# A change to a kernel

A Trainium2 kernel in Tile. Each change is traced through the code before it is run; then its result is given, and at the end why.

## The inputs

From the reference program:

~~~python
D_MODEL = 1024
BATCH = 1
SEQ = 512
DEPTH = 1
SSM_WIDTH = D_MODEL
SSM_GROUP = 16
SSM_GROUPS = SSM_WIDTH // SSM_GROUP
SSM_STATE = 64
SSM_CHUNK = 128
DT_MIN = 1e-3
DT_MAX = 1e-1
HEAD_DIM = 64
HEADS_PER_GROUP = D_MODEL // 128
DILATED_GROUPS = ((128, 1), (512, 4), (2048, 16))
N_DIL = len(DILATED_GROUPS)
ATTN_WIDTH = HEADS_PER_GROUP * HEAD_DIM
QKV_WIDTH = N_DIL * ATTN_WIDTH
ROPE_DIM = HEAD_DIM // 4
ROPE_THETA = 500000.0
Q_BLOCK = 128
NEG_INF = -1e30
EPS = 1e-6
SPLITS = (SSM_WIDTH, SSM_WIDTH, QKV_WIDTH, QKV_WIDTH, QKV_WIDTH, ATTN_WIDTH, D_MODEL, D_MODEL)
IN_WIDTH = sum(SPLITS)
kernel_name = "hybrid_s5_dilated_attn_gated_block"
~~~

The reference program's inputs, by name, type and shape:

~~~text
x: float32 [1, 512, 1024]
positions: int32 [1, 512]
norm_w: float32 [1, 1024]
w_in: float32 [1, 1024, 9216]
lam_re: float32 [1, 64, 64]
lam_im: float32 [1, 64, 64]
log_dt: float32 [1, 64]
b_re: float32 [1, 64, 64, 16]
b_im: float32 [1, 64, 64, 16]
c_re: float32 [1, 64, 16, 64]
c_im: float32 [1, 64, 16, 64]
d_skip: float32 [1, 1024]
w_glu: float32 [1, 1024, 1024]
q_norm_w: float32 [1, 3, 64]
k_norm_w: float32 [1, 3, 64]
w_ssm_out: float32 [1, 1024, 1024]
w_attn_out: float32 [1, 512, 1024]
w_o: float32 [1, 1024, 1024]
~~~

## The kernel

This version passes the check below. Parts that the changes do not touch are left out, as marked.

~~~python
import math
from contextlib import ExitStack, nullcontext
import numpy as np
import concourse.bass as bass
import concourse.tile as tile
from concourse import mybir
from concourse.masks import make_identity
from concourse._compat import with_exitstack
F32 = mybir.dt.float32
F32R = mybir.dt.float32r
I32 = mybir.dt.int32
AF = mybir.ActivationFunctionType
ALU = mybir.AluOpType
AX = mybir.AxisListType
PSUM = bass.MemoryType.PSUM
DRAM = bass.MemoryType.DRAM
P = 128
D = 1024
S = 512
KT = D // P
NB = S // P
G = 64
N = 64
Q = 16
T = 8
C = S // T
NJ = 8
NI = C // NJ
HD = 64
NP = 4
NG = 3
U0, ZS0, Q0, K0, V0, ZA0, RS0, RA0 = 0, 1024, 2048, 3584, 5120, 6656, 7168, 8192
EPS = 1e-6
BIG = 1e30
MAGIC = 12582912.0
# ... lines 36 to 38 left out
GELU_C = 0.7978845608028654
# ... lines 40 to 43 left out
PI_LO = float(np.nextafter(np.float32(math.pi), np.float32(0)))
INV_FREQ = [float(np.float32(np.float64(500000.0) ** np.float64(np.float32(-2.0 * i / 16.0)))) for i in range(8)]
@with_exitstack
def tile_hybrid_block(ctx: ExitStack, tc: tile.TileContext, x, positions, norm_w, w_in, lam_re, lam_im,
# ... lines 48 to 50 left out
    act, dve, pool, sp = nc.scalar, nc.vector, nc.gpsimd, nc.sync
    last = [None]
    in_order = [False]
    def follow():
        return tc.issue_after(last[0].ins) if in_order[0] else nullcontext()
    class pe:
        @staticmethod
        def matmul(*a, **k):
            with follow():
                last[0] = nc.tensor.matmul(*a, **k)
        @staticmethod
        def transpose(*a, **k):
            with follow():
                last[0] = nc.tensor.transpose(*a, **k)
    dbg = dbg or {}
    cst = ctx.enter_context(tc.tile_pool(name="cst", bufs=1))
    wp = ctx.enter_context(tc.tile_pool(name="wp", bufs=3))
    big = ctx.enter_context(tc.tile_pool(name="big", bufs=1))
    tmp = ctx.enter_context(tc.tile_pool(name="tmp", bufs=6))
    sml = ctx.enter_context(tc.tile_pool(name="sml", bufs=2))
    dram = ctx.enter_context(tc.tile_pool(name="dram", bufs=1, space=DRAM))
    psum = ctx.enter_context(tc.tile_pool(name="psum", bufs=1, space=PSUM))
    deal = {"p": [0, 1, 2], "g": [3, 4, 5, 6, 7]}
    dealt = {"p": 0, "g": 0}
    def ps_tile(kind, name):
        tags = deal[kind]
        dealt[kind] += 1
        return psum.tile([P, 512], F32, name=name, tag="b%d" % tags[dealt[kind] % len(tags)])
    scr_t = big.tile([P, 4096], F32, name="scr", tag="s4")
    scr_o = [0]
    def scr(shape, dtype=F32):
        n = int(np.prod(shape[1:]))
        o = scr_o[0]
        scr_o[0] += n
        assert scr_o[0] <= 4096
        v = scr_t[0:shape[0], o:o + n]
        if len(shape) == 3:
            v = v.rearrange("p (a b) -> p a b", b=shape[2])
        elif len(shape) == 4:
            v = v.rearrange("p (a b c) -> p a b c", b=shape[2], c=shape[3])
        return v if dtype == F32 else v.bitcast(dtype)
    def bank(name):
        return ps_tile("g", name)
    def pj_tile():
        return ps_tile("p", "pj")
    def t2k(name, dtype=F32):
        return tmp.tile([P, 512], dtype, name=name, tag="t2k")
    def split(hi, lo, src, scale=1.0, lo_eng=None):
        e = lo_eng or dve
        act.activation(hi, src, AF.Copy, scale=scale)
        if scale == 1.0:
            e.tensor_tensor(lo, src, hi.bitcast(F32), op=ALU.subtract)
        else:
            e.scalar_tensor_tensor(lo, src, scale, hi.bitcast(F32), op0=ALU.mult, op1=ALU.subtract)
    def rsqrt(y, v, shape, ta, tb, iters=3):
        dve.tensor_scalar(ta.bitcast(I32), v.bitcast(I32), 1, None, op0=ALU.logical_shift_right)
        dve.tensor_scalar(y.bitcast(I32), ta.bitcast(I32), -1.0, float(0x5F3759DF), op0=ALU.mult, op1=ALU.add)
        for _ in range(iters):
            dve.tensor_tensor(ta, y, y, op=ALU.mult)
            dve.scalar_tensor_tensor(tb, ta, -0.5, v, op0=ALU.mult, op1=ALU.mult)
            dve.scalar_tensor_tensor(y, tb, 1.5, y, op0=ALU.add, op1=ALU.mult)
    def mm3(o, lh, ll, rh, rl, first, last):
        pe.matmul(o, lh, rh, start=first, stop=False, skip_group_check=True)
        pe.matmul(o, lh, rl, start=False, stop=False, skip_group_check=True)
        pe.matmul(o, ll, rh, start=False, stop=last, skip_group_check=True)
    plan, loaded, look = [], [], 2
    n_ra = 2
    WARM = 38
    def call(at, i):
        for n, f in at:
            if n == i:
                f()
    def section(w, k0, k1, *cols):
        return [w[0][k0 * P:k1 * P, c:c + n] for c, n in cols]
    def cm_spec(w, c0, kts=KT):
        return (section(w, 0, kts, (c0, P)), kts, P)
    def wide_spec(w, *cols):
        return [(section(w, 2 * h, 2 * h + 2, *cols), 2, 512) for h in range(4)]
    for c in range(KT):
        plan.append(cm_spec(w_in, U0 + c * P))
    def head(base, g, hp):
        return (base + g * 512 + hp * P, P)
    order = [("za", c) for c in range(NP)] + [("zs", c) for c in range(KT)] + [("v0", 0), ("v", 0)]
    order += [("rs", c) for c in range(KT)]
    for kind, c in order:
        if kind == "v":
            plan += wide_spec(w_in, head(Q0, 2, 0), head(K0, 2, 0), head(V0, 1, 0), head(V0, 2, 0))
        else:
            plan.append(cm_spec(w_in, {"za": ZA0, "zs": ZS0, "rs": RS0, "ra": RA0, "v0": V0}[kind] + c * P))
    for c in range(KT):
        plan.append(cm_spec(w_glu, c * P))
    for c in range(KT):
        plan.append(cm_spec(w_ssm_out, c * P))
    for hp in range(NP):
        plan += wide_spec(w_in, head(Q0, 0, hp), head(K0, 0, hp), head(Q0, 1, hp), head(K0, 1, hp))
        if hp == 0:
            plan += [cm_spec(w_in, RA0 + c * P) for c in range(n_ra + 1)]
        else:
            plan += wide_spec(w_in, head(Q0, 2, hp), head(K0, 2, hp), head(V0, 1, hp), head(V0, 2, hp))
            plan.append(cm_spec(w_in, V0 + hp * P))
    for c in range(n_ra + 1, KT):
        plan.append(cm_spec(w_in, RA0 + c * P))
    for c in range(KT // 2):
        plan.append((section(w_attn_out, 0, NP, (c * 256, 256)), NP, 256))
    for c in range(2):
        plan += wide_spec(w_o, (c * 512, 512))
    taken = [0]
    def prefetch(n):
        while len(loaded) < min(n, len(plan)):
            loaded.append(load_w(len(loaded)))
    def get_w():
        i = taken[0]
        taken[0] += 1
        prefetch(i + 1 + look)
        return loaded[i]
    raws_in = {}
    last_act = [None]
    def fetch_w(i, raw=None):
        srcs, kts, cols = plan[i]
        if raw is None:
            raw = wp.tile([P, kts, cols], F32, name="w_raw", tag="w_raw", bufs=2)
        w = cols // len(srcs)
        for n, s in enumerate(srcs):
            sp.dma_start(raw[:, :, n * w:(n + 1) * w], s.rearrange("(k p) c -> p k c", p=P))
        raws_in[i] = raw
    def queued_after(ins):
        return tc.issue_after(ins) if ins else nullcontext()
    def load_split(i, n):
        raw = raws_in.pop(i)
        _, kts, cols = plan[i]
        hi = wp.tile([P, kts, cols], F32R, name="w_hi", tag="w_hi")
        lo = wp.tile([P, kts, cols], F32R, name="w_lo", tag="w_lo")
        loaded.append((hi, lo))
        part = [slice(m * kts // n, (m + 1) * kts // n) for m in range(n)]
        def low(m):
            on_dve(lambda: dve.tensor_tensor(lo[:, part[m]], raw[:, part[m]], hi[:, part[m]].bitcast(F32),
                                             op=ALU.subtract))
        for p in part:
            on_act(lambda: act.activation(hi[:, p], raw[:, p], AF.Copy))
        return low
    last_dve = [None]
    def on_act(f):
        with queued_after(last_act[0]):
            last_act[0] = f().ins
    def on_dve(f):
        with queued_after(last_dve[0]):
            last_dve[0] = f().ins
    def load_w(i, hi_behind=None, lo_behind=None):
        if i not in raws_in:
            fetch_w(i)
        raw = raws_in.pop(i)
        _, kts, cols = plan[i]
        hi = wp.tile([P, kts, cols], F32R, name="w_hi", tag="w_hi")
        lo = wp.tile([P, kts, cols], F32R, name="w_lo", tag="w_lo")
        with queued_after(hi_behind):
            last_act[0] = act.activation(hi, raw, AF.Copy).ins
        with queued_after(lo_behind):
            dve.tensor_tensor(lo, raw, hi.bitcast(F32), op=ALU.subtract)
        return hi, lo
    def cm_unit(rh, rl, kts=KT, ps=None, at=()):
        hi, lo = get_w()
        if ps is None:
            ps = pj_tile()
        for k in range(kts):
            if k % 2 == 0:
                call(at, k // 2)
            mm3(ps, hi[:, k], lo[:, k], rh[:, k], rl[:, k], k == 0, k == kts - 1)
        return ps
    ident = cst.tile([P, P], F32, name="ident")
    make_identity(nc, ident)
    nw8 = big.tile([KT, P], F32, name="nw8", tag="s7a")
    lr = scr([G, N])
    li = scr([G, N])
    dt = scr([G, 1])
    eps_t = scr([P, 1])
    dve.memset(eps_t, EPS)
    root = scr([P, NB])
    nwc = cst.tile([P, KT], F32, name="nwc")
    wcol = cst.tile([P, NG, 2], F32, name="wcol")
    room = cst.tile([P, 80], F32, name="room")
    pool.memset(room[:, 0:1], 0.0)
    hT_hi = cst.tile([P, KT, S], F32R, name="hT_hi")
    hT_lo = cst.tile([P, KT, S], F32R, name="hT_lo")
    x_all = big.tile([P, NB, D], F32, name="x_all", tag="s3")
    x_t = [x_all[:, r] for r in range(NB)]
    xv = x[0].rearrange("(i r) d -> r i d", r=NB)
    act.dma_start(x_t[1], xv[1])
    act.dma_start(nw8, norm_w[0].rearrange("(k p) -> k p", p=P))
    on_act(lambda: act.activation(root[:, 0:1], eps_t, AF.Sqrt))
    in_order[0] = True
    warm = bank("warm")
    def warming(n):
        for i in range(n):
            pe.transpose(warm[:, 128 * (i % 4):128 * (i % 4) + 128], ident, ident)
    last[0] = nc.tensor.transpose(warm[:, 0:128], ident, ident)
    warming(WARM)
    nps = bank("nps")
    pe.transpose(nps[:, 0:KT], nw8, ident[:KT, :KT])
    w_early = big.tile([P, 4, KT, P], F32, name="w_early", tag="s2")
    sp.dma_start(x_t[0], xv[0])
    fetch_w(0)
    for r in (2, 3):
        sp.dma_start(x_t[r], xv[r])
        fetch_w(r - 1, w_early[:, 0] if r == 3 else None)
    sp.dma_start(dt, log_dt.rearrange("o g -> g o"))
    sp.dma_start(lr, lam_re[0])
    sp.dma_start(li, lam_im[0])
    ss = scr([P, NB])
    rst = scr([P, NB])
    ra_ = scr([P, NB])
    hv = scr([P, NB])
    junk = big.tile([P, D], F32, name="junk", tag="s6a")
    junk2 = big.tile([P, D], F32, name="junk2", tag="s6b")
    def square(r):
        on_act(lambda: act.activation(junk, x_t[r], AF.Square, accum_out=ss[:, r:r + 1]))
    def square_dve(r):
        on_dve(lambda: dve.tensor_tensor_reduce(junk2, x_t[r], x_t[r], 1.0, 0.0, ALU.mult, ALU.add, ss[:, r:r + 1]))
    def inverse_rms(h):
        w = slice(2 * h, 2 * h + 2)
        on_act(lambda: act.activation(root[:, w], ss[:, w], AF.Sqrt, scale=1.0 / D, bias=eps_t))
        on_dve(lambda: dve.tensor_scalar(hv[:, w], ss[:, w], -0.5 / D, -0.5 * EPS, op0=ALU.mult, op1=ALU.add))
        on_dve(lambda: dve.reciprocal(rst[:, w], root[:, w]))
        on_dve(lambda: dve.tensor_tensor(ra_[:, w], rst[:, w], rst[:, w], op=ALU.mult))
        on_dve(lambda: dve.tensor_tensor(ra_[:, w], ra_[:, w], hv[:, w], op=ALU.mult))
        on_dve(lambda: dve.scalar_tensor_tensor(rst[:, w], ra_[:, w], 1.5, rst[:, w], op0=ALU.add, op1=ALU.mult))
    def scale_act(r, c0=0, c1=D):
        o = x_t[r][:, c0:c1]
        on_act(lambda: act.activation(o, o, AF.Copy, scale=rst[:, r:r + 1]))
    def scale_dve(r, c0, c1):
        o = x_t[r][:, c0:c1]
        on_dve(lambda: dve.tensor_scalar(o, o, rst[:, r:r + 1], None, op0=ALU.mult))
    slot = [(0, 0), (1, 0), (2, 0), (3, 0), (4, 0), (2, 1), (3, 1), (4, 1)]
    def h_turn(h, halves):
        banks = [bank("hps") for _ in range(5)]
        hps = [banks[b][:, 256 * i:256 * i + 256] for b, i in slot]
        for ks in ((range(4), range(4, KT)) if halves else (range(KT),)):
            for r in range(2):
                for kk in ks:
                    pe.transpose(hps[kk][:, r * P:(r + 1) * P], x_t[2 * h + r][:, kk * P:(kk + 1) * P], ident)
        return hps
    def h_split(h, hps, lows=()):
        t = slice(256 * h, 256 * h + 256)
        for kk in range(KT):
            w = nwc[:, kk:kk + 1]
            on_act(lambda: act.activation(hT_hi[:, kk, t], hps[kk], AF.Copy, scale=w))
            call(lows, kk)
            on_dve(lambda: dve.scalar_tensor_tensor(hT_lo[:, kk, t], hps[kk], w, hT_hi[:, kk, t].bitcast(F32),
                                                    op0=ALU.mult, op1=ALU.subtract))
    def first_pass(i, h, passes):
        t = slice(256 * h, 256 * h + 256)
        hi, lo = loaded[i]
        for k, n in passes:
            pe.matmul(first_ps[i][:, t], (hi, hi, lo)[n][:, k], (hT_hi, hT_lo, hT_hi)[n][:, k, t], start=(k, n) == (0, 0),
                      stop=(k, n) == passes[-1], skip_group_check=True)
    by_k = [(k, n) for k in range(KT) for n in (0, 2, 1)]
    early_part, late_part = [(k, n) for k in range(KT) for n in (0, 1)], [(k, 2) for k in range(KT)]
    first_ps = [pj_tile() for _ in range(3)]
    half = D // 2
    square(0)
    square_dve(1)
    inverse_rms(0)
    scale_dve(0, 0, half)
    scale_dve(1, 0, half)
    scale_dve(0, half, D)
    on_dve(lambda: dve.tensor_copy(nwc, nps[:, 0:KT]))
    low = load_split(0, 2)
    scale_act(1, half, D)
    hps = h_turn(0, True)
    low(0)
    h_split(0, hps, [(3, lambda: low(1))])
    low = load_split(1, 1)
    low(0)
    square(2)
    square_dve(3)
    first_pass(0, 0, by_k)
    first_pass(1, 0, early_part + late_part)
    low = load_split(2, 1)
    inverse_rms(1)
    scale_act(2)
    scale_dve(3, 0, half)
    scale_dve(3, half, D)
    scaled = last_dve[0]
    low(0)
    first_pass(2, 0, early_part)
    hps = h_turn(1, False)
    h_split(1, hps)
    hi_done = last_act[0]
    first_pass(2, 0, late_part)
    if "hT" in dbg:
        sp.dma_start(dbg["hT"], hT_hi.bitcast(F32).rearrange("p k s -> p (k s)"))
    ud = dram.tile([8, Q, 8, T, C], F32, name="ud")
    def load_u(j, Uj=None):
        if Uj is None:
            Uj = t2k("Uj")
        sp.dma_start(Uj, ud[j].rearrange("q g s c -> s q g c"))
        return Uj.rearrange("p (g c) -> p g c", g=8)
    coefs = [None]
    def coef(dst, p0, a1, a2, n0, n1, t, eng):
        n, ng = n1 - n0, dst.shape[1]
        sh = [P, ng, n, Q]
        gs = slice(p0, p0 + ng)
        ar = AT[:, 0, gs, n0:n1].unsqueeze(3).broadcast_to(sh)
        ai = AT[:, 1, gs, n0:n1].unsqueeze(3).broadcast_to(sh)
        tv = t[:, 0:ng * n * Q].rearrange("p (g k q) -> p g k q", g=ng, k=n)
        dve.tensor_tensor(dst, a1.unsqueeze(2).broadcast_to(sh), ar, op=ALU.mult)
        eng.tensor_tensor(tv, a2.unsqueeze(2).broadcast_to(sh), ai, op=ALU.mult)
        coefs[0] = dve.tensor_tensor(dst, dst, tv, op=ALU.add).ins
    copied = []
    def u_unit(j, at=(), ps=None):
        if ps is None:
            ps = cm_unit(hT_hi, hT_lo, at=at)
        uT = t2k("uT")
        copied.append(act.copy(uT.rearrange("p (h r i j) -> p r j i h", h=2, r=4, i=NI),
                               ps.rearrange("p (r j i h) -> p r j i h", r=4, h=2, i=NI)).ins)
        sp.dma_start(ud[j].rearrange("q g s c -> g q (s c)"), uT)
    def w_unit(j):
        ba = ab[j % 2][:, 0:8 * T * Q].rearrange("p (a g k q) -> p a g k q", a=2, g=4, k=T)
        p4 = slice(4 * j, 4 * j + 4)
        for a in range(2):
            coef(ba[:, a], 4 * j, BB[:, 1 + a, p4], BB[:, a, p4], 1, T + 1, ab[2][:, 512 * a:], dve)
        W = big.tile([P, 8, P], F32, name="W", tag=("s6a", "s6b")[j % 2])
        for h in range(2):
            ps = bank("wps")
            for g in range(4):
                pe.transpose(ps[:, g * P:(g + 1) * P], ba[:, h, g].rearrange("p k q -> p (k q)"), ident)
            act.copy(W[:, 4 * h:4 * h + 4].rearrange("p g n -> p (g n)"), ps)
        return W
    sza = cst.tile([P, NP, S], F32, name="sza")
    early = {}
    Xs = Xsv = None
    W0, K0B, V0B, Y0 = 16, 49, 74, 88
    def x_unit(j, W):
        Uj = early.pop(j) if j in early else load_u(j)
        ps = bank("xps")
        pv = ps.rearrange("p (a g c) -> p a g c", a=2, g=4)
        for g in range(4):
            for a in range(2):
                for h in range(2):
                    pe.matmul(pv[64 * h:64 * h + 64, a, g, :], W[:, 4 * a + g, 64 * h:64 * h + 64], Uj[:, 2 * g + h, :],
                              start=True, stop=True, skip_group_check=True)
        for a in range(2):
            act.copy(Xsv[:, a, 4 * j:4 * j + 4, NJ:C], pv[:, a, :, 0:C - NJ])
            act.copy(Xsv[:, a, 4 * j:4 * j + 4, 0:NJ], pv[:, a, :, C - NJ:C])
    for i in range(3):
        fetch_w(3 + i, w_early[:, 1 + i])
    for i in range(3):
        first_pass(i, 1, by_k)
    for j in range(3):
        get_w()
        u_unit(j, ps=first_ps[j])
    for j in range(3):
        early[j] = load_u(j, sza[:, j])
    def exp_exact(dst, src, shape, pfx):
        k = scr(shape)
        r = scr(shape)
        m = scr(shape)
        pw2 = scr(shape, I32)
        xs = scr(shape)
        dve.tensor_scalar(m, src, -86.8, None, op0=ALU.is_ge)
        dve.tensor_scalar(xs, src, -86.8, 89.0, op0=ALU.max, op1=ALU.min)
        dve.tensor_scalar(k, xs, LOG2E, MAGIC, op0=ALU.mult, op1=ALU.add)
        dve.tensor_scalar(k, k, MAGIC, None, op0=ALU.subtract)
        dve.scalar_tensor_tensor(r, k, -LN2_HI, xs, op0=ALU.mult, op1=ALU.add)
        dve.scalar_tensor_tensor(r, k, -LN2_LO, r, op0=ALU.mult, op1=ALU.add)
        dve.tensor_scalar(pw2, k, 126.0, 8388608.0, op0=ALU.add, op1=ALU.mult)
# ... lines 416 to 448 left out
    pw = big.tile([G, 2, 9, N], F32, name="pw", tag="s7a")
# ... lines 450 to 468 left out
    H = G // 2
    AT = cst.tile([P, 2, H, 9], F32, name="AT")
    fT = cst.tile([P, 2, H], F32, name="fT")
# ... lines 472 to 474 left out
    A4 = cst.tile([P, 2, 2, H], F32, name="A4")
    dd = big.tile([P, 4096], F32, name="dd", tag="s1")
    D1 = dd[:, 0:1024].rearrange("p (a g q) -> p a g q", a=2, g=H)
    BB = dd[:, 2560:4096].rearrange("p (a g q) -> p a g q", a=3, g=H)
# ... lines 479 to 483 left out
    abt = big.tile([P, 4096], F32, name="ab", tag="s5")
# ... lines 485 to 487 left out
    def f_turn():
        pf = bank("ftp")
        for i, k in enumerate((8, 0)):
            for a in range(2):
                for h in range(2):
                    o = (2 * i + a) * H
                    pe.matmul(pf[64 * h:64 * h + 64, o:o + H], pw[:, a, k], idg[:, h], start=True, stop=True,
                              skip_group_check=True)
        act.copy(fT.rearrange("p a g -> p (a g)"), pf[:, 0:2 * H])
        act.copy(AT[:, :, :, T - 1], pf[:, 2 * H:4 * H].rearrange("p (a g) -> p a g", a=2))
# ... lines 498 to 502 left out
        tv = big.tile([P, 2, H, 4], F32, name="tv", tag="s7b")
# ... lines 504 to 518 left out
    def w_next(j):
        Ws[j] = w_unit(j)
        if j not in early:
            early[j] = load_u(j)
    def x_pair(i):
        for j in (2 * i, 2 * i + 1):
            x_unit(j, Ws.pop(j))
    gd = dram.tile([2, KT, P, S], F32, name="gd")
    def gate_tile():
        return tmp.tile([P, 512], F32, name="th", tag="th", bufs=2)
    def silu2(dst, ps):
        th = gate_tile()
        act.activation(th, ps, AF.Tanh, scale=0.5)
        dve.scalar_tensor_tensor(dst, th, 1.0, ps, op0=ALU.add, op1=ALU.mult)
    def za_unit(c, at=()):
        ps = cm_unit(hT_hi, hT_lo, at=at)
        silu2(sza[:, c], ps)
    def zs_unit(c, at=()):
        ps = cm_unit(hT_hi, hT_lo, at=at)
        z = t2k("z")
        silu2(z, ps)
        sp.dma_start(gd[0, c], z)
    def rs_unit(c, at=()):
        ps = cm_unit(hT_hi, hT_lo, at=at)
        th = gate_tile()
        act.activation(th, ps, AF.Tanh, scale=0.5)
        sp.dma_start(gd[1, c], th)
    rad = dram.tile([KT, P, S], F32, name="rad")
    def ra_unit(c, at=()):
        ps = cm_unit(hT_hi, hT_lo, at=at)
        th = gate_tile() if c <= n_ra else t2k("th")
        act.activation(th, ps, AF.Tanh, scale=0.5)
        sp.dma_start(rad[c], th)
    colt = scr([P, P])
    pool.iota(colt, pattern=[[1, 4], [4, 32]], base=0, channel_multiplier=0, allow_small_or_imprecise_dtypes=True)
    rowt = scr([P, 1])
    jk = scr([P, P])
    dve.tensor_tensor_reduce(jk, colt, ident, 1.0, 0.0, ALU.mult, ALU.add, rowt)
    maskA = cst.tile([P, 2, P], F32, name="maskA")
    dve.tensor_scalar(maskA[:, 0], colt, rowt, BIG, op0=ALU.is_lt, op1=ALU.mult)
    dve.tensor_scalar(maskA[:, 1], colt, rowt, BIG, op0=ALU.is_gt, op1=ALU.mult)
    maskB = cst.tile([P, 2, P], F32, name="maskB")
# ... lines 561 to 570 left out
    maskB_f = maskB.rearrange("p a k -> p (a k)")
    def wide_granule(th, tl, at=(), halved=False):
        pss = [pj_tile() for _ in range(NB)] + ([bank("pj")] if halved else [])
        for kq in range(4):
            hi, lo = get_w()
            for r in range(NB):
                call(at, 4 * kq + r)
                parts = [(pss[r], slice(0, 512))]
                if halved and r == NB - 1:
                    parts = [(pss[r], slice(0, 256)), (pss[NB], slice(256, 512))]
                for ps, c in parts:
                    for k in range(2):
# ... lines 583 to 586 left out
    def v0_unit(hp, V, at=()):
        ps = cm_unit(hT_hi, hT_lo, at=at)
        vt = t2k("vt")
        act.copy(vt.rearrange("p (b r j) -> p r b j", r=4, b=4), ps.rearrange("p (r b j) -> p r b j", r=4, b=4))
        def finish():
            pt = bank("vtp")
            for b in range(NB):
                pe.transpose(pt[:, b * P:(b + 1) * P], vt[:, b * P:(b + 1) * P], ident)
            act.copy(V[:, 0].rearrange("p b c -> p (b c)"), pt)
        return finish
    qd = dram.tile([2, P, 512], F32, name="qd")
    def qv_granule(V, at=()):
        few = dict(deal)
        deal.update(p=[0, 1, 2, 3], g=[4, 5, 6, 7])
        pss = wide_granule(hT_hi, hT_lo, at)
        deal.update(few)
        for b in range(2):
            qs = t2k("qs")
            for i in range(2):
                r = 2 * b + i
                act.copy(qs[:, 256 * i:256 * i + 256], pss[r][:, 0:256])
                act.copy(V[:, 1:3, r], pss[r][:, 256:512].rearrange("p (g c) -> p g c", g=2))
            sp.dma_start(qd[b], qs)
    def new_v():
        return big.tile([P, NG, NB, P], F32, name="V", tag="s6a")
    scn = big.tile([P, 4096], F32, name="scn", tag="s3")
    A4x = scn[:, 0:1024].rearrange("p (o a m) -> p o a m", o=2, a=2)
    tas = [scn[:, 1024 * i:1024 * i + 1024].rearrange("p (o a m) -> p o a m", o=2, a=2) for i in (1, 2)]
    E = scn[:, 3072:3584].rearrange("p (a m) -> p a m", a=2)
    pwx = scn[:, 3584:3840].rearrange("p (k a g) -> p k a g", k=4, a=2)
    A64 = scn[:, 3840:3968].rearrange("p (o a g) -> p o a g", o=2, a=2)
    n_ta = [0]
    H = G // 2
    def scan_tables():
        dve.tensor_copy(A4x.rearrange("p o a m -> p (o a) m").rearrange("p x (g j) -> p (x g) j", j=NJ),
                        A4.rearrange("p o a g -> p (o a g)").unsqueeze(2).broadcast_to([P, 4 * H, NJ]))
        for k in range(3):
            re, im = (A4[:, 0, 0], A4[:, 1, 0]) if k == 0 else (pwx[:, k - 1, 0], pwx[:, k - 1, 1])
            t = pwx[:, 3]
            dve.tensor_tensor(t[:, 0], re, re, op=ALU.mult)
            dve.tensor_tensor(t[:, 1], im, im, op=ALU.mult)
            dve.tensor_tensor(pwx[:, k, 0], t[:, 0], t[:, 1], op=ALU.subtract)
            dve.scalar_tensor_tensor(pwx[:, k, 1], re, 2.0, im, op0=ALU.mult, op1=ALU.mult)
        for i in range(2):
            dve.tensor_copy(A64[:, i, i], pwx[:, 2, 0])
        dve.tensor_copy(A64[:, 1, 0], pwx[:, 2, 1])
        dve.tensor_scalar(A64[:, 0, 1], pwx[:, 2, 1], -1.0, None, op0=ALU.mult)
    def step(dst, prev, x):
        ta = tas[n_ta[0] % 2]
        n_ta[0] += 1
        sh = [P, 2, 2 * H, NJ]
        dve.tensor_tensor(ta.rearrange("p o a (g j) -> p o (a g) j", j=NJ),
                          prev.rearrange("p a g j -> p (a g) j").unsqueeze(1).broadcast_to(sh),
                          A4x.rearrange("p o a (g j) -> p o (a g) j", j=NJ), op=ALU.mult)
        tv = ta.rearrange("p o a (g j) -> p o a g j", j=NJ)
        dve.tensor_tensor(dst, x, tv[:, :, 0], op=ALU.add)
        done[0] = dve.tensor_tensor(dst, dst, tv[:, :, 1], op=ALU.add).ins
    done = [None]
    Ev = E.rearrange("p a (g j) -> p a g j", j=NJ)
    def run_end(i):
        step(Ev, Xs[:, :, :, 1] if i == 1 else Ev, Xs[:, :, :, (i + 1) % NI])
    def run_carry(j):
        t = tas[0][:, :, :, 0:H]
        dve.tensor_tensor(t, Ev[:, :, :, j - 1].unsqueeze(1).broadcast_to([P, 2, 2, H]), A64, op=ALU.mult)
        cur = Ev[:, :, :, j]
        for i in range(2):
            dve.tensor_tensor(cur, cur, t[:, :, i], op=ALU.add)
    def run_first():
        S0 = Xs[:, :, :, 0]
        dve.tensor_copy(S0[:, :, :, 1:NJ], Ev[:, :, :, 0:NJ - 1])
        dve.memset(S0[:, :, :, 0:1], 0.0)
    def tables_last():
        with tc.issue_after(coefs[0]):
            scan_tables()
    scan_work = []
    scan_work += [lambda i=i: run_end(i) for i in range(1, NI)]
    scan_work += [lambda j=j: run_carry(j) for j in range(1, NJ)]
    scan_work += [run_first]
    scan_work += [lambda i=i: step(Xs[:, :, :, i], Xs[:, :, :, i - 1], Xs[:, :, :, i]) for i in range(1, NI)]
    V = new_v()
    fin = []
    def filler(kind, c, at):
        if kind == "v0":
            fin.append(v0_unit(0, V, at))
        elif kind == "v":
            qv_granule(V, at)
        else:
            {"u": u_unit, "za": za_unit, "zs": zs_unit, "rs": rs_unit}[kind](c, at=at)
    Mb = [dd[:, o:o + 1024].rearrange("p (g k) -> p g k", g=8) for o in (0, 1024, 2048)]
    def c_load(j):
        cn = cns[j] = sml.tile([P, P], F32, name="cn")
        for i, c in enumerate((c_im, c_re)):
            cv = c[0, 8 * j:8 * j + 8].rearrange("(m two) p n -> two m p n", two=2)
            for h in range(2):
                sp.dma_start(cn[64 * i:64 * i + 64, 64 * h:64 * h + 64], cv[h])
    def d_load(j):
        dg = dgs[j] = sml.tile([Q, 8, Q], F32, name="dg", bufs=3)
        sp.dma_start(dg.rearrange("q g p -> q (g p)"), d_skip[0:1, j * P:(j + 1) * P].to_broadcast([Q, P]))
        pool.tensor_tensor(dg, dg, ident[0:Q, 0:Q].unsqueeze(1).broadcast_to([Q, 8, Q]), op=ALU.mult)
    def ca_turn(j):
        ps = bank("cps")
        pe.transpose(ps[:, 0:P], cns.pop(j), ident)
        p3 = sml.tile([P, 3, 4, Q], F32, name="p3", bufs=3)
        p3f = p3.rearrange("p a g q -> p (a g q)")
        act.copy(p3f[:, 0:64], ps[:, 64:128])
        act.activation(p3f[:, 64:192], ps[:, 0:128], AF.Copy, scale=-1.0)
        p3s[j] = p3
    def ca_coef(j):
        p3 = p3s.pop(j)
        ca = ab[j % 3].rearrange("p (a g k q) -> p a g k q", a=2, g=4, k=9)
        for a in range(2):
            coef(ca[:, a], 4 * j, p3[:, a], p3[:, a + 1], 0, 9, abt[:, 3 * nca:], dve)
        cas[j] = ca
    def m_unit(j, ca, dg):
        kt = big.tile([Q, 8, T, Q], F32, name="kt", tag=("s7a", "s7b")[j % 2])
        ps = [bank("kps") for _ in range(2)]
        for c in range(2):
            for m in range(4):
                for h in range(2):
                    sl = slice(64 * h, 64 * h + 64)
                    pe.matmul(ps[h][32 * m:32 * m + Q, 0:P], BB[sl, 1 + c, 4 * j + m, :], ca[sl, c, m, 1:9, :],
                              start=c == 0, stop=c == 1, skip_group_check=True, tile_position=(64 * h, 32 * m))
        for m in range(4):
            for h in range(2):
                act.copy(kt[:, 2 * m + h].rearrange("q k p -> q (k p)"), ps[h][32 * m:32 * m + Q, 0:P])
        pool.tensor_tensor(kt[:, :, T - 1, :], kt[:, :, T - 1, :], dg, op=ALU.add)
        M = Mb[j % 3]
        for t in range(T):
            pool.dma_start(M[Q * t:Q * t + Q, :, 0:P - Q * t], kt[:, :, t:].rearrange("q g k p -> q g (k p)"))
        return M
    def y_unit(j, ca, M, Uj):
        ysb = t2k("ysb").rearrange("c (t m) -> c t m", t=4)
        ps = [bank("yps") for _ in range(2)]
        def o(m, h, f):
            return ps[h][64 - 64 * f:128 - 64 * f, m * C:(m + 1) * C]
        for m in range(4):
            for h in range(2):
                for f in range(2):
                    pe.matmul(o(m, h, f), Uj[:, 2 * m + h, :], M[:, 2 * m + h, 64 * f:64 * f + 64], start=m == 0, stop=False,
                              skip_group_check=True)
        for m in range(4):
            for a in range(2):
                for f in range(2):
                    for h in range(2):
                        sl = slice(64 * h, 64 * h + 64)
                        pe.matmul(o(m, h, f), Xsv[sl, a, 4 * j + m], ca[sl, a, m, 4 * f:4 * f + 4, :], start=False,
                                  stop=a == 1, skip_group_check=True)
        yv = ysb.rearrange("c t (m two q) -> c two m t q", two=2, q=Q)
        for h in range(2):
            act.copy(yv[:, h], ps[h][:, 0:256].rearrange("c (m t q) -> c m t q", m=4, t=4))
        return ysb
    def g_turn(ysb):
        yT = bank("yT")
        for r in range(NB):
            pe.transpose(yT[:, r * P:(r + 1) * P], ysb[:, NB - 1 - r], ident)
        yv = yT.rearrange("p (r h i j) -> p r j i h", h=2, r=4, i=NI)
        s = t2k("gs")
        sv = s.rearrange("p (r j i h) -> p r j i h", r=4, h=2, i=NI)
        act.copy(sv, yv)
        return s
    def gelu(j, s, gT_hi, gT_lo):
        q = t2k("gq")
        act.activation(q, s, AF.Square, scale=math.sqrt(0.044715))
        dve.scalar_tensor_tensor(q, q, 1.0, s, op0=ALU.add, op1=ALU.mult)
        act.activation(q, q, AF.Tanh, scale=GELU_C)
        dve.scalar_tensor_tensor(q, q, 1.0, s, op0=ALU.add, op1=ALU.mult)
        split(gT_hi[:, j], gT_lo[:, j], q, scale=0.5)
    cns, p3s, cas, dgs, Ms, Us, ysbs = {}, {}, {}, {}, {}, {}, {}
    uss = big.tile([P, 2 * 512], F32, name="uss", tag="s6b")
    def make_m(j):
        Ms[j] = m_unit(j, cas[j], dgs.pop(j))
    def load_us(j):
        Us[j] = load_u(j, uss[:, 512 * (j % 2):512 * (j % 2) + 512])
    def clear_m():
        for M in Mb:
            pool.memset(M, 0.0)
    gTs = []
    def y_turn(j):
        if j == 0:
            gTs.append(big.tile([P, KT, S], F32R, name="gT_hi", tag="s3"))
            gTs.append(big.tile([P, KT, S], F32R, name="gT_lo", tag="s4"))
        return g_turn(ysbs.pop(j))
    def chunk(j):
        ysbs[j] = y_unit(j, cas[j], Ms.pop(j), Us.pop(j))
        if j + 3 < 8:
            ca_coef(j + 3)
        if j + 2 < 8:
            make_m(j + 2)
        if j > 0:
            s = y_turn(j - 1)
        else:
            turn_next(0)
        if j + 2 < 8:
            load_us(j + 2)
        if j > 0:
            gelu(j - 1, s, *gTs)
        if j + 4 < 8:
            d_load(j + 4)
    def turn_next(j):
        ca_turn(j + 4)
        if j + 6 < 8:
            c_load(j + 6)
    def behind_scan(j):
        with tc.issue_after(done[0]):
            ca_coef(j)
    def scanning(i, n):
        for f in scan_work[i * len(scan_work) // n:(i + 1) * len(scan_work) // n]:
            f()
    def begin_x():
        nonlocal Xs, Xsv
        Xs = big.tile([P, 2, G // 2, NI, NJ], F32, name="Xs", tag="s2")
        Xsv = Xs.rearrange("p a g i j -> p a g (i j)")
    events = [(3, begin_x), (6, lambda: early.update({3: load_u(3, sza[:, 3])})), (5, f_turn)]
    events += [(W0 + 5 + 6 * i, lambda i=i: x_pair(i)) for i in range(4)]
    events += [(W0 + 3 * j - (j == 2), lambda j=j: w_next(j)) for j in range(8)]
    events += [(W0 + 24, clear_m), (K0B, lambda: make_m(0)), (K0B, lambda: make_m(1))]
    for j in range(4):
        events += [((W0 + 11, W0 + 17, W0 + 23, K0B)[j], lambda j=j: ca_turn(j)),
                   ((W0 + 7, W0 + 8, W0 + 12, K0B)[j], lambda j=j: d_load(j))]
        if j < 3:
            events.append(((W0 + 25, W0 + 25, Y0)[j], lambda j=j: ca_coef(j) if j < 2 else behind_scan(j)))
    events += [((W0 + 7, W0 + 8, W0 + 12, W0 + 18, W0 + 24, K0B)[j], lambda j=j: c_load(j)) for j in range(6)]
    events += [(Y0 + (11 * j + 1) // 3 + 2, lambda j=j: turn_next(j)) for j in range(1, 4)]
    events += [(W0 + 16, tables_last)]
    events += [(W0 + 26 + 4 * i, lambda i=i: scanning(i, 11)) for i in range(11)]
    events += [(V0B, lambda: fin.pop()()), (Y0 - 10, lambda: load_us(0)), (Y0 - 10, lambda: load_us(1))]
    events += [(Y0 + (11 * j + 1) // 3, lambda j=j: chunk(j)) for j in range(8)] + [(Y0 + 28, lambda: gelu(7, y_turn(7), *gTs))]
    events = sorted(enumerate(events), key=lambda e: (e[1][0], e[0]))
    events = [e for _, e in events]
    b0 = 0
    for kind, c in [("u", j) for j in range(3, 8)] + order:
        n = 16 if kind == "v" else 4
        filler(kind, c, [(b - b0, f) for b, f in events if b0 <= b < b0 + n])
        b0 += n
    for b, f in events:
        assert b < b0
    gT_hi, gT_lo = gTs
    if "gT" in dbg:
        sp.dma_start(dbg["gT"], gT_hi.bitcast(F32).rearrange("p k s -> p (k s)"))
    def new_raw(i):
        return big.tile([P, NB, 256], F32, name="qraw", tag=("s7a", "s7b")[i])
    def qk_norm(gs, raws, sq):
        n = 4 * len(gs)
        v = sml.tile([P, 32], F32, name="qv", bufs=1)[:, 0:NB * n]
        rstd = sml.tile([P, 32], F32, name="qrstd", bufs=1)[:, 0:NB * n]
        qa = sml.tile([P, 32], F32, name="qa", bufs=1)[:, 0:NB * n]
        qb = sml.tile([P, 32], F32, name="qb", bufs=1)[:, 0:NB * n]
        dve.tensor_scalar(v.rearrange("p (r h) -> p r h", r=NB), sq, 1.0 / HD, EPS, op0=ALU.mult, op1=ALU.add)
        rsqrt(rstd, v, [P, NB * n], qa, qb)
        rs = rstd.rearrange("p (r h) -> p r h", r=NB)
        for i, (g, raw) in enumerate(zip(gs, raws)):
            rv = raw.rearrange("p r (h d) -> p r h d", h=4)
            dve.tensor_tensor(rv, rv, rs[:, :, 4 * i:4 * i + 4].unsqueeze(3).broadcast_to([P, NB, 4, HD]), op=ALU.mult)
            t1 = sml.tile([P, NB * 2, 2, 16], F32, name="rt1", bufs=1)
            t2 = sml.tile([P, NB * 2, 2, 16], F32, name="rt2", bufs=1)
# ... lines 842 to 850 left out
    def qk_turn(g, raw, QT, KA, KB, turned=(0, 1)):
        for a in turned:
            ps = bank("qtp")
            pn = ps.rearrange("p (b r j) -> p r b j", r=4, b=4)
            for r in range(NB):
                o = pn[:, r] if g == 0 else ps[:, r * P:(r + 1) * P]
                pe.transpose(o, raw[:, r, a * P:(a + 1) * P], ident)
            if a == 0 or g == 0:
                parts = [(slice(0, P), QT[0][:, g], QT[1][:, g]) if a == 0 else (slice(0, P), KA[0], KA[1])]
            else:
                parts = [(slice(64 * h, 64 * h + 64), KB[0][64 * h:64 * h + 64, g - 1, h],
                          KB[1][64 * h:64 * h + 64, g - 1, h]) for h in range(2)]
            for sl, hi, lo in parts:
                w = wcol[sl, g, a:a + 1]
                act.activation(hi, ps[sl], AF.Copy, scale=w)
                dve.scalar_tensor_tensor(lo, ps[sl], w, hi.bitcast(F32), op0=ALU.mult, op1=ALU.subtract)
    def squares(sq, src):
        n = src.shape[1]
        s = t2k("qsq")
        act.activation(s[:, 0:n], src, AF.Square)
        sv = s[:, 0:n]
        sv = sv.rearrange("p (h d) -> p h d", d=HD) if len(sq.shape) == 2 else sv.rearrange("p (r h d) -> p r h d", r=2, d=HD)
        dve.tensor_reduce(sq, sv, AX.X, ALU.add)
    def qk_first(at=()):
        pss = wide_granule(hT_hi, hT_lo, at)
        raws = [new_raw(0), new_raw(1)]
        sq = sml.tile([P, NB, 8], F32, name="ssq")
        for r in range(NB):
            for i in range(2):
                act.copy(raws[i][:, r], pss[r][:, 256 * i:256 * i + 256])
            squares(sq[:, r], pss[r])
        qk_norm((0, 1), raws, sq)
        return raws
    def qk_second(at):
        pss = wide_granule(hT_hi, hT_lo, at)
        raw = new_raw(0)
        V = new_v()
        sq = sml.tile([P, NB, 8], F32, name="ssq")[:, :, 0:4]
        for r in range(NB):
            act.copy(raw[:, r], pss[r][:, 0:256])
            squares(sq[:, r], pss[r][:, 0:256])
            act.copy(V[:, 1:3, r], pss[r][:, 256:512].rearrange("p (g c) -> p g c", g=2))
        qk_norm((2,), [raw], sq)
        return raw, V
    def qk_third():
        raw = ptb[:, 0:2].rearrange("p a (b c) -> p (a b) c", c=256)
        for b in range(2):
            sp.dma_start(ptb[:, b], qd[b])
        sq = sml.tile([P, NB, 8], F32, name="ssq")[:, :, 0:4]
        for b in range(2):
            squares(sq[:, 2 * b:2 * b + 2], ptb[:, b])
        qk_norm((2,), [raw], sq)
        return raw
    Pts, sts = {}, {}
    def soft(hp, h, kind, b, src):
        n0 = P if kind == 0 and b == 0 else 0
        st = sts[hp]
        o = Pts[hp][:, h, kind, b, n0:256]
        nm = st[:, kind, 0, h, b:b + 1]
        dve.tensor_tensor_reduce(o, src[:, n0:256], (maskA_f, maskB_f)[kind][:, n0:256], 1.0, 3.0e38,
                                 ALU.add, ALU.min, nm)
        act.activation(o, o, AF.Exp, bias=nm, scale=-1.0, accum_out=st[:, kind, 1, h, b:b + 1])
    def new_scores(hp):
        if hp not in Pts:
            Pts[hp] = big.tile([P, 2, 2, NB, 256], F32, name="Pt", tag="s3")
            sts[hp] = sml.tile([P, 2, 2, 2, NB], F32, name="st")
    def dilated(hp, bs, QT, KA, KB):
        new_scores(hp)
        pss = {}
        for b in bs:
            cb = slice(b * P, (b + 1) * P)
            pss[b] = bank("sps")
            pv = pss[b].rearrange("p (h g k) -> p h g k", h=2, g=2)
            for g in range(2):
                mm3(pv[:, :, g], QT[0][:, 1 + g, cb], QT[1][:, 1 + g, cb], KB[0][:, g, :, cb], KB[1][:, g, :, cb],
                    True, True)
        for b in bs:
            for h in range(2):
                soft(hp, h, 1, b, pss[b][:, h * 256:(h + 1) * 256])
    def local(hp, QT, KA, KB):
        new_scores(hp)
        pss = [[bank("sps") for _ in range(2)] for _ in range(2)]
        for b in range(NB):
            bb, i = b // 2, b % 2
            cb = slice(b * P, (b + 1) * P)
            ks = slice(max(b - 1, 0) * P, (b + 1) * P)
            cols = slice(i * 256 + (P if b == 0 else 0), (i + 1) * 256)
            for n, (x_, y_) in enumerate(((0, 0), (0, 1), (1, 0))):
                for h in range(2):
                    po = slice(64 * h, 64 * h + 64)
                    pe.matmul(pss[bb][h][:, cols], QT[x_][po, 0, cb], KA[y_][po, ks], start=n == 0, stop=n == 2,
                              skip_group_check=True)
        for bb in range(2):
            for h in range(2):
                for i in range(2):
                    soft(hp, h, 0, 2 * bb + i, pss[bb][h][:, i * 256:(i + 1) * 256])
    def settle(hp):
        Pt, st = Pts[hp], sts[hp]
        sw = sml.tile([P, 2, 2, NB], F32, name="sw")
# ... lines 950 to 952 left out
        d = sml.tile([P, 2, 2, NB], F32, name="sd")
        nm = sml.tile([P, 2, NB], F32, name="snm")
        f = sml.tile([P, 2, 2, NB], F32, name="sf")
        lt = sml.tile([P, 2, NB], F32, name="slt")
# ... lines 957 to 965 left out
        fb = sml.tile([P, 2, NB], F32, name="sfb")
# ... lines 967 to 969 left out
        for kind in range(2):
            for b in range(NB):
                for h in range(2):
                    n0 = P if kind == 0 and b == 0 else 0
                    o = Pt[:, h, kind, b, n0:256]
                    s = d[:, 0, h, b:b + 1] if kind == 0 else fb[:, h, b:b + 1]
                    dve.tensor_scalar(o, o, s, None, op0=ALU.mult)
    def p_turn(hp, kind, bb):
        Pt = Pts[hp]
        k0 = 1 if kind == 0 and bb == 0 else 0
        for h in range(2):
            ps = bank("ptp")
            for i in range(2):
                for k in range(2):
                    if 2 * i + k < k0:
                        continue
                    pe.transpose(ps[:, (2 * i + k) * P:(2 * i + k + 1) * P],
                                 Pt[:, h, kind, 2 * bb + i, k * P:(k + 1) * P], ident)
            if kind == 0:
# ... lines 989 to 997 left out
    def values(hp):
        V = Vs.pop(hp)
        ot = bank("ot")
        ov = ot.rearrange("d (r b j) -> d b r j", r=4, b=4)
        for kind in range(2):
            for b in range(NB):
                bb, i = b // 2, b % 2
                for k in range(2):
                    if kind == 0 and b == 0 and k == 0:
                        continue
                    for h in range(2):
                        po = slice(64 * h, 64 * h + 64)
                        if kind == 0:
                            v = V[:, 0, b - 1 + k, po]
                            o = ov[po, b]
                        else:
                            v = V[:, 1 + k, b, po]
                            o = ot[po, b * P:(b + 1) * P]
                        first = kind == 0 and b == 0
                        pe.matmul(o, v, pts[kind, bb, h][:, (2 * i + k) * P:(2 * i + k + 1) * P], start=first,
                                  stop=kind == 1 and b == NB - 1 and k == 1, skip_group_check=True)
        at = t2k("at")
        dve.scalar_tensor_tensor(at, ot, 0.5, sza[:, hp], op0=ALU.mult, op1=ALU.mult)
# ... lines 1021 to 1024 left out
    def room_of(shape, dtype=F32):
        n = int(np.prod(shape[1:]))
        v = rt[:, used[0]:used[0] + n]
        used[0] += n
        if len(shape) == 3:
            v = v.rearrange("p (a b) -> p a b", b=shape[2])
        return v if dtype == F32 else v.bitcast(dtype)
# ... lines 1032 to 1053 left out
    def turn_wcol():
        wps = bank("wcp")
        pe.transpose(wps[:, 0:P], wqt, ident)
        for a in range(2):
            dve.tensor_scalar(wcol[:, :, a], wps[:, a * NG:a * NG + NG], (-0.125, 1.0)[a], None, op0=ALU.mult)
        pool.memset(wcol[0:16], 1.0)
        pool.memset(wcol[64:80], 1.0)
    tC = cst.tile([P, NG, NB, 2, 16], F32, name="tC")
    tS = cst.tile([P, NG, NB, 2, 16], F32, name="tS")
# ... lines 1063 to 1071 left out
    yT_hi = big.tile([P, KT, S], F32R, name="yT_hi", tag="s1")
    yT_lo = big.tile([P, KT, S], F32R, name="yT_lo", tag="s2")
# ... lines 1074 to 1084 left out
    m1 = big.tile([P, KT, S], F32, name="m1", tag="s5")
    def gate(c):
        r = t2k("rl")
        sp.dma_start(r, gd[1, c])
        return r
    def merge(c, r, ps):
        dve.scalar_tensor_tensor(m1[:, c], r, 1.0, ps, op0=ALU.add, op1=ALU.mult)
# ... lines 1092 to 1106 left out
    qkp = [big.tile([P, 4096], F32R, name="qkp", tag=t) for t in ("s1", "s2")]
    QT = [t[:, 0:1536].rearrange("p (g s) -> p g s", g=NG) for t in qkp]
    KA = [t[:, 1536:2048] for t in qkp]
    KB = [t[:, 2048:4096].rearrange("p (g h s) -> p g h s", g=2, h=2) for t in qkp]
    zf = t2k("zf")
    pool.memset(zf, 0.0)
    for t in KB:
        for g in range(2):
            for h in range(2):
                z = slice(64 - 64 * h, 128 - 64 * h)
                act.copy(t[z, g, h], zf[z])
    QK = (QT, KA, KB)
    ptb = big.tile([P, 4, 512], F32, name="ptb", tag="s6b")
    PT = [ptb[:, i] for i in range(4)]
    aT = big.tile([P, 2, NP, S], F32R, name="aT", tag="s4")
    dealt["g"] = -1
    def skip_bank():
        dealt["g"] += 1
# ... lines 1125 to 1127 left out
    def turn(hp, g, a):
        return lambda: qk_turn(g, (raws[0], raws[1], raw)[g], *QK, turned=(a,))
# ... lines 1130 to 1132 left out
    def scoring(hp, n, fin):
        return [(n, turn(hp, 2, 0)), (n, turn(hp, 2, 1)), (n, fin),
                (n + 3, lambda: dilated(hp, (0, 1), *QK)), (n + 4, lambda: dilated(hp, (2, 3), *QK)),
                (n + 7, lambda: local(hp, *QK)), (n + 7, lambda: settle(hp))]
    def scoring_first(n):
        return [(0, turn(0, 1, 0)), (0, turn(0, 1, 1)), (n, lambda: local(0, *QK)), (n + 2, turn(0, 2, 0)),
                (n + 2, turn(0, 2, 1)), (n + 2, skip_bank), (n + 6, lambda: dilated(0, (0, 1), *QK)),
                (n + 7, lambda: dilated(0, (2, 3), *QK)), (n + 7, lambda: settle(0))]
    def turning(hp, n):
        return [(n + i, lambda kind=kind, bb=bb: p_turn(hp, kind, bb))
                for i, (kind, bb) in enumerate(((0, 0), (0, 1), (1, 0), (1, 1)))]
# ... lines 1144 to 1163 left out
    mT_hi = big.tile([P, KT, S], F32R, name="mT_hi", tag="s1")
    mT_lo = big.tile([P, KT, S], F32R, name="mT_lo", tag="s2")
# ... lines 1166 to 1184 left out
    xr = big.tile([P, NB, D], F32, name="xr", tag="s3")
    sp.dma_start(xr, x[0].rearrange("(i r) d -> i r d", r=NB))
    ov = out[0].rearrange("(i r) d -> i r d", r=NB)
    for cc in range(2):
        pss = wide_granule(mT_hi, mT_lo, halved=cc == 1)
        for r in range(NB):
            ob = t2k("ob")
            for n, h in enumerate(((0, 256), (256, 512)) if (cc, r) == (1, NB - 1) else ((0, 512),)):
                c, cols = slice(*h), slice(cc * 512 + h[0], cc * 512 + h[1])
                dve.tensor_tensor(ob[:, c], pss[r + n][:, c], xr[:, r, cols], op=ALU.add)
                (sp, act)[n].dma_start(ov[:, r, cols], ob[:, c])
_INS = ["x", "positions", "norm_w", "w_in", "lam_re", "lam_im", "log_dt", "b_re", "b_im", "c_re", "c_im",
        "d_skip", "w_glu", "q_norm_w", "k_norm_w", "w_ssm_out", "w_attn_out", "w_o"]
_OUTS = [((1, 512, 1024), "float32")]
def kernel(**inputs):
# ... lines 1200 to 1203 left out
    from concourse.bass_utils import run_bass_kernel_spmd as _run
    nc = _bacc.Bacc("TRN2", target_bir_lowering=False, num_devices=1)
    arrays, args = {}, []
    for name in _INS:
        a = _np.ascontiguousarray(inputs[name])
        arrays[f"in_{name}_dram"] = a
        args.append(nc.dram_tensor(f"in_{name}_dram", a.shape, _mybir.dt.from_np(a.dtype), kind="ExternalInput").ap())
    for i, (shape, dtype) in enumerate(_OUTS):
        dt = _mybir.dt.from_np(_np.dtype(dtype))
        args.append(nc.dram_tensor(f"out_{i}_dram", shape, dt, kind="ExternalOutput").ap())
    with _tile.TileContext(nc, schedule_with_timeline_sim=True) as tc:
        tile_hybrid_block(tc, *args)
    r = _run(nc, [arrays], core_ids=[0])
# ... lines 1217 to 1219 left out
~~~

## The check

Each version is built for the chip and then run in the instruction-level simulator with its race detector on. The run must end, and the outputs must be finite and agree with the reference within bounds. A version can fail by a data race, a semaphore race, a deadlock, NaN or inf, wrong values, a read of memory that it has not written, or a refusal by the build. The simulator fills memory that was never written with NaN and refuses most reads of bytes that still belong to an earlier tile. Tile gives a tile its slot at its first write; tiles of one tag take their slots in the order in which the code first writes them, while other ready work may be reordered; a deadlock over slots is found when the kernel is built.

## Change 1, to the kernel above

~~~diff
--- before.py
+++ after.py
@@ -719,18 +719,31 @@
         ps = [bank("yps") for _ in range(2)]
         def o(m, h, f):
             return ps[h][64 - 64 * f:128 - 64 * f, m * C:(m + 1) * C]
-        for m in range(4):
-            for h in range(2):
-                for f in range(2):
-                    pe.matmul(o(m, h, f), Uj[:, 2 * m + h, :], M[:, 2 * m + h, 64 * f:64 * f + 64], start=m == 0, stop=False,
-                              skip_group_check=True)
-        for m in range(4):
+        def inner(m, h, k, f):
+            rows = slice(64 * k, 64 * k + 64)
+            pe.matmul(o(m, h, f), Uj[rows, 2 * m + h, :], M[rows, 2 * m + h, 64 * f:64 * f + 64],
+                      start=m == 0 and k == (h if f == 0 else 0), stop=False, skip_group_check=True)
+        def outer(m, h, a, f):
+            sl = slice(64 * h, 64 * h + 64)
+            pe.matmul(o(m, h, f), Xsv[sl, a, 4 * j + m], ca[sl, a, m, 4 * f:4 * f + 4, :], start=False, stop=a == 1,
+                      skip_group_check=True)
+        for m in range(5):
             for a in range(2):
-                for f in range(2):
-                    for h in range(2):
-                        sl = slice(64 * h, 64 * h + 64)
-                        pe.matmul(o(m, h, f), Xsv[sl, a, 4 * j + m], ca[sl, a, m, 4 * f:4 * f + 4, :], start=False,
-                                  stop=a == 1, skip_group_check=True)
+                if m < 4:
+                    inner(m, 0, a, 0)
+                    inner(m, 1, 1 - a, 0)
+                    inner(m, a, 0, 1)
+                if m > 0:
+                    outer(m - 1, 1, a, 1)
+                    if m == 4:
+                        outer(0, 0, a, 0)
+                        outer(0, 1, a, 0)
+                        outer(0, 0, a, 1)
+        for m in range(1, 4):
+            for a in range(2):
+                outer(m, 0, a, 0)
+                outer(m, 1, a, 0)
+                outer(m, 0, a, 1)
         yv = ysb.rearrange("c t (m two q) -> c two m t q", two=2, q=Q)
         for h in range(2):
             act.copy(yv[:, h], ps[h][:, 0:256].rearrange("c (m t q) -> c m t q", m=4, t=4))
~~~

### Trace

1. The diff has one hunk, inside `y_unit`.
 - The first loop (16 matmuls of 128 contraction rows) becomes `inner(m, h, k, f)`, with 64 contraction rows `64k:64k+64` of `Uj` and `M`.
 - The second loop's body becomes `outer(m, h, a, f)` with unchanged operands.
 - A loop `m in range(5)` mixes inner and outer calls, and a loop `m in range(1, 4)` issues the remaining outer calls.
 - The start flag becomes `m == 0 and k == (h if f == 0 else 0)`.
 - Buffers touched are `Uj`, `M`, `Xsv`, `ca` and two PSUM tiles `ps[0]`, `ps[1]` from `bank("yps")`. No tag, tile or DMA is added.

2. Is any product lost? For f=0 both k=0 and k=1 are issued: `inner(m, 0, a, 0)` gives k=0 then 1, and `inner(m, 1, 1 - a, 0)` gives k=1 then 0. For f=1, `inner(m, a, 0, 1)` gives h=0 then h=1, with k=0 only. The dropped part is `M[64:128, :, 64:128]`. `m_unit` writes `M[Q * t:Q * t + Q, :, 0:P - Q * t]`. For t=4 that is rows 64:80, columns 0:64, and for t=7 rows 112:128, columns 0:16. Rows from 64 on never get a column at or above 64. `clear_m` zeroes each `Mb` once at W0+24, before `make_m` at K0B, and the three slots repeat the same pattern. The dropped products are with zeros, so the sum is unchanged.

3. Are all outer products present? There should be 4 m × 2 h × 2 a × 2 f = 32. `outer(m - 1, 1, a, 1)` for m=1..4 gives h=1, f=1, all m, both a: 8. The `m == 4` block gives m=0 for the three other (h, f) pairs: 6. The last loop gives m=1..3 for those pairs: 18. The total is 32, none doubled.

4. Do the start flags clear a sum already begun? `o(m, h, f)` is bank h, partitions 64:128 for f=0 and 0:64 for f=1, columns 64m:64m+64. Per the Trainium skill's PSUM page, a first matmul clears the bits of the whole bank on the quadrants it writes.
 - Bank 0, upper: the first write is `inner(0, 0, 0, 0)`, k=0=h, start true. The next is k=1, start false, and adds.
 - Bank 1, upper: the first write is `inner(0, 1, 1, 0)`, k=1=h, start true. The next is k=0, start false.
 - Bank 0, lower: `inner(0, 0, 0, 1)` starts. Bank 1, lower: `inner(0, 1, 0, 1)` starts at a=1.
 - The earliest outer call is at m=1, after all four starts. For m=1..3 the bits of those columns are clear, so the first write overwrites and later ones add. Numerically the groups are sound when writes land in issue order.

5. Operand legality: `Uj[64:128]` and `M[64:128]` both start at partition 64, and the output starts at 0 or 64. The outer calls already pair a 64-row operand at base 64 with outputs at 0 or 64. The new shapes are the same kind, all F32, with 64 output columns. `Uj` and `M` are written whole by `load_us` and `make_m` before the reads, and Tile tracks those accesses.

6. The row tiles are what changes most. A matmul on rows 0:64 is row tile R0, and one on rows 64:128 is R1. Before the change the inner matmuls used all rows, and the outer ones had `sl` and `ps[h]` indexed by the same h, so R0 wrote only bank 0 and R1 only bank 1. Now the mapping at m=0, by bank (b0, b1) and partition half, is:
 - a=0: (R0, b0, upper), (R1, b1, upper), (R0, b0, lower).
 - a=1: (R1, b0, upper), (R0, b1, upper), (R0, b1, lower).
 Both row tiles write both banks. Is anything between R0 and R1 on b0 upper enough to order them? The R1 matmul of a=1 follows the earlier R1 upper matmul on the same part of the array, which began after the R0 one. That spacing may serve on the chip, but no semaphore stands there.

7. The middle trip, m=1, has the added outer call:
 - a=0: (R0, b0, upper), (R1, b1, upper), (R0, b0, lower), then `outer(0, 1, 0, 1)` = (R1, b1, lower). Adjacent R0/R1 pairs use different banks here.
 - a=1: `inner(1, 0, 1, 0)` = (R1, b0, upper); `inner(1, 1, 0, 0)` = (R0, b1, upper); `inner(1, 1, 0, 1)` = (R0, b1, lower); `outer(0, 1, 1, 1)` = (R1, b1, lower).
 The last two are neighbours: `o(1, 1, 1)` is `ps[1][0:64, 64:128]` from rows 0:64, and `o(0, 1, 1)` is `ps[1][0:64, 0:64]` from rows 64:128. They share bank and quadrants and come from different row tiles.

8. Does queue order close it? The Trainium skill's tensor page says matmuls in distinct row groups run concurrently, starting about 4 ns apart. Its PSUM page says different row tiles cannot access one bank at the same time, that software must synchronise them, and that two such writes into one bank × quadrant raise the collision error. Disjoint columns do not help, since the rule goes by bank × quadrant. In-order start and finish does not keep two 64-column streams apart.

9. Does Tile add a wait? For two TensorE instructions in one bank it gives queue order only, which is stated not to suffice across row tiles. `pe.matmul` adds `tc.issue_after`, a NoSync edge on the same queue, so it fixes issue order and waits for nothing. `skip_group_check=True` adds no ordering. The pair stays unordered.

10. Other trips: m=2 and m=3 repeat the a=1 pair (R0, b1, lower) then (R1, b1, lower). At m=4 no inner call is left, and the outer calls are again R0→b0, R1→b1, as in the last loop. So the adjacent pair occurs three times per chunk, over eight chunks. The copies `act.copy(yv[:, h], ps[h]...)` depend on the writes through Tile and close.

11. Weighing: coverage, zeros, start flags and operands close. What remains is R0 and R1 writing bank 1, partitions 0:64, back to back at a=1 for m=1..3, with only queue order between them. That pair is in the program on every schedule. The uncertainty is whether the simulator's detector treats row tiles as concurrent writers; if it does not, the values would be right. The forecast is a PSUM bank conflict, reported as a data race.

Verdict before the run: it fails with a data race (chance of passing: 35 in 100).

### Result

The version failed with a data race.

~~~text
PsumBankConflict: PSUM bank conflict (core 0): PE WRITE(yps_1914) and the earlier PE WRITE(yps_1914) both use PSUM bank 1, partitions 64-95, and nothing orders them: the earlier instruction is PE instruction #985 and engine PE is only synchronized with PE instructions through #912. PSUM collision: two Tensor Engine matmuls from different row tiles (stationary operands at SBUF partitions 0 and 64, tiling mode 64x64) write the same PSUM bank quadrant (partitions 64-127 and 64-127) without ordering. The PE array runs different row tiles of one tiling mode concurrently; on trn2 this is NRT error 1004 (PSUM_COLLISION) at 4 or more fp32 columns per matmul and silently wrong sums at 1-2 columns.
Prior Instruction I-1916 :  PE Matmult wait:S[DMASW0_49]>=16 out=[dt.float32@yps_1914_set+32768:[[512, 64], [1, 64]]] in=[dt.float32@dd_500_set:[[4096, 64], [1, 64]], dt.float32@uss_524_set:[[1024, 64], [1, 64]]] start_tensor_calc=True stop_tensor_calc=False tile_size=(64, 64) tile_position=(0, 64) 
Current Instruction I-1919 :  PE Matmult out=[dt.float32@yps_1914_set+32768:[[512, 64], [1, 64]]] in=[dt.float32@dd_500_set+262144:[[4096, 64], [1, 64]], dt.float32@uss_524_set+65536:[[1024, 64], [1, 64]]] start_tensor_calc=False stop_tensor_calc=False tile_size=(64, 64) tile_position=(64, 64) 
~~~

## Trying a fix

The two writes are `inner(0, 0, 0, 0)` (I-1916) and, three calls later, `inner(0, 0, 1, 0)` (I-1919). Both outputs are at +32768 = 64 × 512, so they are `ps[0][64:128, 0:64]`; the current one alone reads from +262144 = 64 × 4096 in `dd` and +65536 = 64 × 1024 in `uss`, hence row tile 64. PSUM bank 1 is the physical bank. Step 6 listed this pair; step 11 named a later one. The split by `k` set it off, as `o` picks the bank by `h`. Each row tile needs its own bank. Both `h` fit in one bank as 2 × 256 columns, so indexing by row tile mends the inner/outer pairs too; the partial sums must then be added outside PSUM.

~~~diff
--- before.py
+++ after.py
@@ -718,14 +718,14 @@
         ysb = t2k("ysb").rearrange("c (t m) -> c t m", t=4)
         ps = [bank("yps") for _ in range(2)]
-        def o(m, h, f):
-            return ps[h][64 - 64 * f:128 - 64 * f, m * C:(m + 1) * C]
+        def o(k, m, h, f):
+            return ps[k][64 - 64 * f:128 - 64 * f, (4 * h + m) * C:(4 * h + m + 1) * C]
         def inner(m, h, k, f):
             rows = slice(64 * k, 64 * k + 64)
-            pe.matmul(o(m, h, f), Uj[rows, 2 * m + h, :], M[rows, 2 * m + h, 64 * f:64 * f + 64],
-                      start=m == 0 and k == (h if f == 0 else 0), stop=False, skip_group_check=True)
+            pe.matmul(o(k, m, h, f), Uj[rows, 2 * m + h, :], M[rows, 2 * m + h, 64 * f:64 * f + 64],
+                      start=m == 0 and k == h, stop=k != h, skip_group_check=True)
         def outer(m, h, a, f):
             sl = slice(64 * h, 64 * h + 64)
-            pe.matmul(o(m, h, f), Xsv[sl, a, 4 * j + m], ca[sl, a, m, 4 * f:4 * f + 4, :], start=False, stop=a == 1,
-                      skip_group_check=True)
+            pe.matmul(o(h, m, h, f), Xsv[sl, a, 4 * j + m], ca[sl, a, m, 4 * f:4 * f + 4, :],
+                      start=(m, h, a, f) == (0, 1, 0, 1), stop=a == 1, skip_group_check=True)
         for m in range(5):
             for a in range(2):
@@ -747,5 +747,8 @@
         yv = ysb.rearrange("c t (m two q) -> c two m t q", two=2, q=Q)
         for h in range(2):
-            act.copy(yv[:, h], ps[h][:, 0:256].rearrange("c (m t q) -> c m t q", m=4, t=4))
+            cols, r = slice(256 * h, 256 * h + 256), slice(64 - 64 * h, P)
+            act.copy(yv[:, h], ps[0][:, cols].rearrange("c (m t q) -> c m t q", m=4, t=4))
+            dve.tensor_tensor(yv[r, h], yv[r, h], ps[1][r, cols].rearrange("c (m t q) -> c m t q", m=4, t=4),
+                              op=ALU.add)
         return ysb
     def g_turn(ysb):
~~~

Rows 0:64 write only `ps[0]` and rows 64:128 only `ps[1]`. Each written half-bank gets one start, on its first write; `ps[1][0:64]` starts at `outer(0, 1, 0, 1)`. `ps[1][0:64, 0:256]` is never written, and the add for h=0 skips it by reading partitions 64:128. No tile or bank is added. The main risks are the new DVE adds, with one PSUM input each, and their place in the schedule. Both look small against the closed conflict. Chance of passing: 88 in 100.

The patched version passed the check.

The pass confirms that the version with `ps[k]` builds, runs without a reported race and gives values within bounds; it was not run on a chip. It cures the fault and keeps the 64-row split and the skipped zeros, giving up evacuation by ACT alone: two DVE adds per chunk follow the copies. "Each row tile needs its own bank" is too strong, since the rule goes by bank × quadrant. The `stop=k != h` flags were not tested alone.

## Why change 1 failed

The rule that decides the case comes from the PSUM page of the Trainium skill and from the message: different row tiles of one tiling mode may not write one bank × quadrant without ordering, and queue order does not count as ordering. It holds for two halves of one sum as well.

Before the change no inner sum was split by rows, and each outer row half h wrote only `ps[h]`.

A chip is at risk too: the PSUM page measured error 1004 for such writes at 4 or more fp32 columns, and these have 64. This kernel on a chip: not run.

The trace in hindsight. The forecast was right. Step 9 decided it: queue order does not suffice across row tiles.

Step 11, "What remains is R0 and R1 writing bank 1, partitions 0:64", is false: other quadrants remained as well, `ps[0]`, partitions 64:128, among them, and the message names that one, at m=0. Step 6 had listed it and left it open with "That spacing may serve on the chip"; the checker does not accept the spacing.

Step 5, "`Uj` and `M` are written whole by `load_us` and `make_m`", is false for `M`: `make_m` writes columns `0:P - Q * t`, and `clear_m` supplies the zeros.

Step 11's doubt whether the detector treats row tiles as concurrent is settled: it does. The adjacent pairs of step 7 are not named by the message; in the patched version their two row tiles write different banks.

To carry over. When a matmul's contraction is split into 64-row halves, list for each PSUM bank × quadrant the row tiles that write it, starting from the first trip and including non-adjacent pairs. Two row tiles of one tiling mode there need ordering beyond the queue, even when they accumulate one sum.
